# A change to a kernel

A Trainium2 kernel in Tile for eight cores. Each change is traced through the code before it is run; then its result is given, and at the end why.

## The inputs

From the reference program:

~~~python
D_MODEL = 1024
BATCH = 1
SEQ = 512
DEPTH = 2
HEAD_DIM = 64
RET_HEADS = 4
RET_DK = 64
RET_DV = 128
DIL_HEADS = 4
SB_HEADS = 4
MIX_WIDTH = RET_HEADS * RET_DV + DIL_HEADS * HEAD_DIM + SB_HEADS * HEAD_DIM
IN_SIZES = (RET_HEADS * RET_DK, RET_HEADS * RET_DK, RET_HEADS * RET_DV, RET_HEADS * RET_DV,
            DIL_HEADS * HEAD_DIM, DIL_HEADS * HEAD_DIM, DIL_HEADS * HEAD_DIM,
            SB_HEADS * HEAD_DIM, SB_HEADS * HEAD_DIM, SB_HEADS * HEAD_DIM)
IN_WIDTH = sum(IN_SIZES)
D_FF = 2816
BLOCK = 128
RET_CHUNK = 128
WINDOWS = (128, 512, 2048)
DILATIONS = (1, 4, 16)
ROPE_THETA = 10000.0
ALPHA = (2.0 * DEPTH) ** 0.25
BETA = (8.0 * DEPTH) ** -0.25
LN_EPS = 1e-5
GN_EPS = 1e-6
FFN_RES = 0.5
N_MOD = 9
kernel_name = 'hybrid_retention_dilated_stickbreak_macaron'
_drawn_inputs = setup_float32
def setup_float32(seed: int = 0) -> dict:
    key = jax.random.key(0)
    ks = jax.random.split(key, 16)
    f32 = jnp.float32
    nrm = lambda k, shape, scale: jax.random.normal(k, shape, f32) * scale
    return {
        'x': nrm(ks[0], (BATCH, SEQ, D_MODEL), 1.0),
        'c': nrm(ks[1], (BATCH, D_MODEL), 1.0),
        'w_ada': nrm(ks[2], (DEPTH, D_MODEL, N_MOD * D_MODEL), 0.3 * D_MODEL ** -0.5),
        'b_ada': nrm(ks[3], (DEPTH, N_MOD * D_MODEL), 0.01),
        'ln_gain': 1.0 + nrm(ks[4], (DEPTH, 3, D_MODEL), 0.01),
        'ln_bias': nrm(ks[5], (DEPTH, 3, D_MODEL), 0.01),
        'ffn1_w_gate': nrm(ks[6], (DEPTH, D_MODEL, D_FF), D_MODEL ** -0.5),
        'ffn1_w_up': nrm(ks[7], (DEPTH, D_MODEL, D_FF), D_MODEL ** -0.5),
        'ffn1_w_down': nrm(ks[8], (DEPTH, D_FF, D_MODEL), BETA * D_FF ** -0.5),
        'w_in': nrm(ks[9], (DEPTH, D_MODEL, IN_WIDTH), D_MODEL ** -0.5),
        'w_out': nrm(ks[10], (DEPTH, MIX_WIDTH, D_MODEL), BETA * MIX_WIDTH ** -0.5),
        'ffn2_w_gate': nrm(ks[11], (DEPTH, D_MODEL, D_FF), D_MODEL ** -0.5),
        'ffn2_w_up': nrm(ks[12], (DEPTH, D_MODEL, D_FF), D_MODEL ** -0.5),
        'ffn2_w_down': nrm(ks[13], (DEPTH, D_FF, D_MODEL), BETA * D_FF ** -0.5),
    }
def setup_float32(seed=0):
    import zlib
    import numpy as np
    out = dict(_drawn_inputs(seed))
    spreads = {}
    factors = {'b_ada': 5.388}
    for name, (base, spread) in spreads.items():
        noise = np.random.default_rng([zlib.crc32(name.encode()), seed]).standard_normal(out[name].shape)
        drawn = base * np.exp(spread * noise) if base else spread * noise
        out[name] = __import__('jax').numpy.asarray(drawn.astype(out[name].dtype))
    for name, factor in factors.items():
        out[name] = (out[name] * factor).astype(out[name].dtype)
    return out
def setup_inputs():
    return {k: jnp.asarray(v).astype(jnp.bfloat16) for k, v in setup_float32(0).items()}
~~~

## The kernel

This version passes the check below. Parts that the changes do not touch are left out, as marked.

~~~python
import math
import numpy as np
import ml_dtypes
from concourse import bass, mybir
BF = mybir.dt.bfloat16
F32 = mybir.dt.float32
U32 = mybir.dt.uint32
I32 = mybir.dt.int32
ACT = mybir.ActivationFunctionType
ALU = mybir.AluOpType
G = [list(range(8))]
DEPTH, D, KT, FFC = 2, 1024, 8, 352
ALPHA = (2.0 * DEPTH) ** 0.25
NEG = -1.0e30
FFT = [(0, 128), (128, 128), (256, 96)]
AX = ("core_a", "core_b", "hbm")
def input_shard_spec():
    return {
        "ffn1_w_gate": (None, None, AX),
        "ffn1_w_up": (None, None, AX),
        "ffn1_w_down": (None, AX, None),
        "ffn2_w_gate": (None, None, AX),
        "ffn2_w_up": (None, None, AX),
        "ffn2_w_down": (None, AX, None),
    }
# ... lines 26 to 47 left out
        for H in range(2):
# ... lines 49 to 51 left out
    retm = np.zeros((2, 128, 6, 128), np.float32)
# ... lines 53 to 75 left out
        retm=retm.reshape(256, 768).astype(bf), sbm=sbm.reshape(256, 768).astype(bf),
# ... lines 77 to 80 left out
def kernel(tc, ins, outs):
# ... lines 82 to 88 left out
    with contextlib.ExitStack() as st:
        E = st.enter_context
        cp = E(tc.sbuf_pool(name="const", bufs=1))
        ov = E(tc.sbuf_pool(name="ov", bufs=1))
        wk = E(tc.sbuf_pool(name="work", bufs=1))
# ... lines 94 to 97 left out
        xs = ov.tile([128, 4, 1024], BF, name="xs", offset=36864)
# ... lines 99 to 103 left out
        def mm_tile(shape, name="mm", dt=F32):
            return pm.tile(shape, dt, name=name, tag="mm")
        nc.scalar.preload_act_table_set("natural_log_exp_and_others")
        cst = cp.tile([128, 4, 128], BF, name="cst_s")
        nc.scalar.dma_start(out=cst[:].rearrange("p a b -> p (a b)"), in_=tabs["cst"][:, :])
        ident, perm, ones_d, ones_v = (cst[:, i, :] for i in range(4))
        c8 = cp.tile([8, 128], BF, name="c8")
        nc.scalar.dma_start(out=c8[:], in_=c_in[:, :].rearrange("o (k p) -> (o k) p", p=128))
        lnp = cp.tile([96, 128], BF, name="lnp")
        nc.scalar.dma_start(out=lnp[0:48, :], in_=ins["ln_gain"].rearrange("l s (k p) -> (l s k) p", p=128))
        nc.scalar.dma_start(out=lnp[48:96, :], in_=ins["ln_bias"].rearrange("l s (k p) -> (l s k) p", p=128))
        bad = cp.tile([72, 2, 128], BF, name="bad")
        nc.scalar.dma_start(out=bad[:], in_=b_ada.rearrange("l (g p) -> g l p", p=128))
        queue = []
        def piece(nbytes, fn, run=1024):
            queue.append((nbytes / 360e3 * (2.3 if run < 512 else 1.0), fn))
        issued = []
        def dep_on(ins, on):
            tc.add_manual_dep(ins, on.name, mybir.DependencyInfo(mybir.DependencyClass.Sync, mybir.DependencyReason.DATA), reason="pace")
        def pump(budget, after=None, deep=3):
            first = True
            while queue and budget > 0:
                us, fn = queue.pop(0)
                budget -= us
                d = fn().ins
                if after is not None and first:
                    dep_on(d, after)
                if len(issued) >= deep:
                    dep_on(d, issued[-deep])
                issued.append(d)
                first = False
        wt = {}
        def load_wa(nm, l, c0, n, off):
            t = ov.tile([128, KT, n, 128], BF, name=f"wa_{nm}", offset=off)
            wt[nm] = t
            src = w_ada[l].rearrange("(k p) c -> p k c", p=128)
            for k0 in range(0, KT, 4):
                piece(128 * 4 * n * 256, lambda k0=k0: nc.sync.dma_start(
                    out=t[:, k0:k0 + 4].rearrange("p k t c -> p k (t c)"),
                    in_=src[:, k0:k0 + 4, bass.ds(pid * (128 * n) + c0, 128 * n)]))
        W = {}
        def load_ffn(l, n):
# ... lines 146 to 148 left out
            wg = pl.tile([128, KT, FFC], BF, name=f"wg{l}{n}", **of(0))
            wu = pl.tile([128, KT, FFC], BF, name=f"wu{l}{n}", **of(5632))
            wd = pl.tile([128, 3, D], BF, name=f"wd{l}{n}", **of(11264))
# ... lines 152 to 159 left out
        def load_mix(l):
            wi = ov.tile([128, KT, 768], BF, name="wi0", offset=45056) if l == 0 else cp.tile([128, KT, 768], BF, name="wi1")
# ... lines 162 to 167 left out
            wo = ov.tile([128, 2, D], BF, name="wo0", offset=57344) if l == 0 else cp.tile([128, 2, D], BF, name="wo1")
            W[f"mix{l}"] = (wi, wo)
            def tail():
                piece(128 * 2048, lambda: nc.sync.dma_start(out=wo[:, 0, :], in_=w_out[l, bass.ds(head * 128, 128), :]))
                piece(64 * 2048, lambda: nc.sync.dma_start(out=wo[0:64, 1, :], in_=w_out[l, bass.ds(head * 64 + 512, 64), :]))
                piece(64 * 2048, lambda: nc.sync.dma_start(out=wo[64:128, 1, :], in_=w_out[l, bass.ds(head * 64 + 768, 64), :]))
            return tail
        xo = cp.tile([64, 1024], BF, name="xo")
        load_wa("a", 0, 0, 3, 0)
        def load_x(b0, b1):
            piece(128 * (b1 - b0) * 2048, lambda: nc.sync.dma_start(
                out=xs[:, b0:b1, :], in_=x[0, b0 * 128:b1 * 128, :].rearrange("(b p) d -> p b d", p=128)))
# ... lines 180 to 195 left out
        ktab = cp.tile([128, 2, 512], BF, name="ktab_s")
        qtab = cp.tile([128, 2, 2, 128], BF, name="qtab_s")
        retm = cp.tile([128, 768], BF, name="retm_s")
        sbm = cp.tile([128, 768], BF, name="sbm_s")
        lnc = cp.tile([128, 768], F32, name="lnc_s")
        def table(tl, nm, base, nb):
            piece(nb, lambda: nc.sync.dma_start(out=tl, in_=tabs[nm][bass.ds(base * 128, 128), :]))
# ... lines 203 to 217 left out
        cst2 = cst[:].rearrange("p a b -> p (a b)")
        def warm(n):
            if n:
                pw = mm_tile([128, 512], "pw")
                for _ in range(n):
                    nc.tensor.matmul(pw[:], lhsT=ident, rhs=cst2, start=True, stop=True)
        def tr(out_ap, in_ap):
            nc.tensor.transpose(out_ap, in_ap, ident[0:in_ap.shape[0], 0:in_ap.shape[0]])
# ... lines 226 to 228 left out
        cT = cp.tile([128, 8], F32, name="cT")
        nc.vector.tensor_copy(out=cT[:], in_=pc[:])
        cth = cp.tile([128, 8], F32, name="cth")
        nc.scalar.activation(cth[:], cT[:], ACT.Exp, scale=-1.0)
        nc.scalar.activation(cth[:], cth[:], ACT.Ln, bias=1.0)
        nc.scalar.activation(cth[:], cth[:], ACT.Exp, scale=-1.0)
        nc.vector.tensor_tensor(out=cth[:], in0=cth[:], in1=cT[:], op=ALU.mult)
        cond = cp.tile([128, 8], BF, name="cond")
        nc.vector.tensor_copy(out=cond[:], in_=cth[:])
        def small():
            tr(pt[:, 8:104], lnp[:])
            tr(pt[:, 104:176], bad[:, 0, :])
            tr(pt[:, 176:248], bad[:, 1, :])
            nc.vector.tensor_copy(out=lnT[:].rearrange("p a b c -> p (a b c)"), in_=pt[:, 8:104])
            nc.vector.tensor_copy(out=badT[:].rearrange("p a b -> p (a b)"), in_=pt[:, 104:248])
        lnT = cp.tile([128, 2, 6, 8], F32, name="lnT")
        badT = cp.tile([128, 2, 72], F32, name="badT")
        mod = cp.tile([128, 2, 72], F32, name="mod")
        mod1 = cp.tile([128, 2, 72], F32, name="mod1")
        EXTRA = []
        SENT = []
        def ada(nm, parts, ride=True):
            n = sum(wt[w].shape[2] for w, _, _ in parts)
            pa = mm_tile([128, 512], "pa")
            o = 0
            for w, _, _ in parts:
                for t in range(wt[w].shape[2]):
                    for k in range(KT):
                        nc.tensor.matmul(pa[:, o:o + 1], lhsT=wt[w][:, k, t, :], rhs=cond[:, k:k + 1], start=(k == 0), stop=(k == KT - 1))
                    o += 1
            loc = cp.tile([128, n], F32, name=f"loc{nm}")
            nc.vector.tensor_copy(out=loc[:], in_=pa[:, 0:n])
            gat = cp.tile([128, 8, n], F32, name=f"gat{nm}")
            if ride:
                EXTRA.append((gat, loc))
            else:
                with tc.collective(replica_groups=G, shared_outs=[gat[:]], sems=1) as cc:
                    (recv,) = cc.sems
                    inc = cc.remote_dma_broadcast_einops(gat[:], loc[:], remote_sem=recv, repeat="R p f -> S p R f")
                    SENT.append(tc.keep_in_program_order(nc.gpsimd.nop()).ins)
                    cc.wait_inc(recv, inc, acquire=[gat[:]])
            yield
            o = 0
            for w, l, g0 in parts:
                per = wt[w].shape[2]
                ng = 8 * per
                nc.vector.tensor_tensor(
                    out=mod[:, l, g0:g0 + ng].rearrange("p (r t) -> p r t", r=8), in0=gat[:, :, o:o + per],
                    in1=badT[:, l, g0:g0 + ng].rearrange("p (r t) -> p r t", r=8), op=ALU.add)
                nc.vector.tensor_scalar(out=mod1[:, l, g0:g0 + ng], in0=mod[:, l, g0:g0 + ng], scalar1=1.0, scalar2=None, op0=ALU.add)
                o += per
        def mcol(t, l, n):
            return t[:, l, n * 8:(n + 1) * 8]
        hT = {}
        def xt(H):
            px = [mm_tile([128, 4, 2, 128], "px", BF) for _ in range(2)]
            for cc_ in range(2):
                for k in range(KT):
                    tr(px[k % 2][:, k // 2, cc_, :], xs[:, 2 * H + cc_, k * 128:(k + 1) * 128])
                if cc_ == 0:
                    yield
            yield
            hT[H] = wk.tile([128, 8, KT, 32], BF, name=f"hT{H}", tag=f"hT{H}")
            for k in range(KT):
                o = hT[H][:, :, k, :].rearrange("p r (c i) -> p c r i", c=2)
                i_ = px[k % 2][:, k // 2].rearrange("p c (r i) -> p c r i", r=8)
                if k % 2:
                    nc.scalar.activation(o, i_, ACT.Identity, scale=mcol(mod1, 0, 1)[:, k:k + 1], bias=mcol(mod, 0, 0)[:, k:k + 1])
                else:
                    nc.vector.tensor_scalar(out=o, in0=i_, scalar1=mcol(mod1, 0, 1)[:, k:k + 1],
                                            scalar2=mcol(mod, 0, 0)[:, k:k + 1], op0=ALU.mult, op1=ALU.add)
        xA, xB = xt(0), xt(1)
        next(xA)
# ... lines 302 to 304 left out
        pump(sum(us for us, _ in upfront) - 1e-3, after=SENT[-1], deep=4)
        small()
        next(xA)
        for _ in first:
            pass
        for _ in xA:
            pass
        xa = {}
        def own_x():
            pxo = mm_tile([128, KT, 64], "pxo", BF)
            for k in range(KT):
                tr(pxo[:, k, :], xo[:, k * 128:(k + 1) * 128])
            for H in range(2):
                xa[H] = wk.tile([128, KT, 32], F32, name=f"xa{H}", tag=f"xa{H}")
                nc.vector.tensor_scalar(out=xa[H][:], in0=pxo[:, :, 32 * H:32 * H + 32], scalar1=ALPHA, scalar2=None, op0=ALU.mult)
        gate = {}
        hA, hB, xg, xb = {}, {}, {}, {}
        def vecs(l, sidx):
            n = 3 * sidx
            gt = cp.tile([128, 8], F32, name=f"gate{l}{sidx}")
            nc.vector.tensor_scalar(out=gt[:], in0=mcol(mod1, l, n + 2), scalar1=(1.0 if sidx == 1 else 0.5), scalar2=None, op0=ALU.mult)
            gate[l, sidx] = gt
        def lnvecs(l, sidx):
            li = l * 3 + sidx
            gn, bs = lnT[:, 0, li, :], lnT[:, 1, li, :]
            last = l == DEPTH - 1 and sidx == 2
            a = cp.tile([128, 8], F32, name=f"hA{li}")
            b = cp.tile([128, 8], F32, name=f"hB{li}")
            hA[li], hB[li] = a, b
            if last:
                nc.vector.tensor_copy(out=a[:], in_=gn)
                nc.vector.tensor_copy(out=b[:], in_=bs)
                return
            l2, s2 = (l, sidx + 1) if sidx < 2 else (l + 1, 0)
            sh, sc1 = mcol(mod, l2, 3 * s2), mcol(mod1, l2, 3 * s2 + 1)
            nc.vector.tensor_tensor(out=a[:], in0=gn, in1=sc1, op=ALU.mult)
            nc.vector.tensor_tensor(out=b[:], in0=bs, in1=sc1, op=ALU.mult)
            nc.vector.tensor_tensor(out=b[:], in0=b[:], in1=sh, op=ALU.add)
            g2 = cp.tile([128, 8], F32, name=f"xg{li}")
            b2 = cp.tile([128, 8], F32, name=f"xb{li}")
            nc.vector.tensor_scalar(out=g2[:], in0=gn, scalar1=ALPHA, scalar2=None, op0=ALU.mult)
            nc.vector.tensor_scalar(out=b2[:], in0=bs, scalar1=ALPHA, scalar2=None, op0=ALU.mult)
            xg[li], xb[li] = g2, b2
        vecs(0, 0)
        def rstd_of(ps, n, eps, nm, mid=None):
            v = wk.tile([128, n], F32, name=f"ln_{nm}", tag=f"ln_{nm}")[:]
            m = ps[:, 0, :]
            q = wk.tile([128, n], F32, name=f"lq_{nm}", tag=f"lq_{nm}")
            y = wk.tile([128, n], F32, name=f"ly_{nm}", tag=f"ly_{nm}")
            nc.scalar.activation(q[:], ps[:, 0, :], ACT.Square)
            nc.vector.scalar_tensor_tensor(out=v, in0=ps[:, 1, :], scalar=eps, in1=q[:], op0=ALU.add, op1=ALU.subtract)
            nc.vector.tensor_scalar(out=v, in0=v, scalar1=eps, scalar2=None, op0=ALU.max)
            nc.scalar.activation(q[:], v, ACT.Ln)
            nc.scalar.activation(y[:], q[:], ACT.Exp, scale=-0.5)
            if mid is not None:
                mid(m)
            return m, y[:]
        def exchange(dst, src, mid=None, **kw):
            with tc.collective(replica_groups=G, shared_outs=[dst], sems=1) as cc:
                (recv,) = cc.sems
                inc = cc.remote_dma_broadcast_einops(dst, src, remote_sem=recv, **kw)
                SENT.append(tc.keep_in_program_order(nc.gpsimd.nop()).ins)
                if mid is not None:
                    with tc.issue_after(SENT[-1]):
                        mid()
                cc.wait_inc(recv, inc, acquire=[dst])
        def exchange2(shapes, nm, srcs):
            dst = [wk.tile(sh, BF, name=f"{nm}{j}", tag=f"{nm}{j}") for j, sh in enumerate(shapes)]
            ex = [EXTRA.pop()] if EXTRA else []
            outs_ = [d[:] for d in dst] + [g[:] for g, _ in ex]
            with tc.collective(replica_groups=G, shared_outs=outs_, sems=2 + len(ex)) as cc:
                incs = [cc.remote_dma_broadcast_einops(d[:], s_, remote_sem=sem, rearrange="R p S f -> S p R f")
                        for d, s_, sem in zip(dst, srcs, cc.sems)]
                incs += [cc.remote_dma_broadcast_einops(g[:], l_[:], remote_sem=cc.sems[2], repeat="R p f -> S p R f") for g, l_ in ex]
                SENT.append(tc.keep_in_program_order(nc.gpsimd.nop()).ins)
                for d, inc, sem in zip(outs_, incs, cc.sems):
                    cc.wait_inc(sem, inc, acquire=[d])
            return dst
        def bc(ap, n):
            return ap.unsqueeze(2).to_broadcast([128, 8, n])
        RV = {}
        def gated(o, ps, l, sidx, k0, n):
            t = o.shape[3]
            g = gate[l, sidx][:, k0:k0 + n].unsqueeze(2).to_broadcast([128, n, 8 * t]).rearrange("p k (r t) -> p k r t", r=8)
            return nc.vector.tensor_tensor(out=o.rearrange("p r k t -> p k r t"), in0=ps.rearrange("p k (r t) -> p k r t", r=8), in1=g, op=ALU.mult)
        def post(l, sidx, H):
            mixer, recv = sidx == 1, RV[H]
            li = l * 3 + sidx
            ps = pz.tile([128, KT, 32], F32, name="pzs", tag="z")
            if not mixer:
                pv_ = ps[:].rearrange("p (a j b) t -> p j a (b t)", a=2, j=2)
                for j in range(2):
                    for r in range(8):
                        nc.tensor.matmul(pv_[:, j], lhsT=ident, rhs=recv[j][:, r, :].rearrange("p (a f) -> p a f", a=2), start=(r == 0), stop=(r == 7))
            else:
                for hf in range(2):
                    for c_ in range(2):
                        for j in range(4):
                            nc.tensor.matmul(ps[:, 4 * hf:4 * hf + 4, c_ * 16:(c_ + 1) * 16], lhsT=ident,
                                             rhs=recv[hf][:, 2 * j + c_, :].rearrange("p (k i) -> p k i", k=4), start=(j == 0), stop=(j == 3))
            zz = wk.tile([128, KT, 2, 32], BF, name="zz", tag=f"zz{H}")
            nc.vector.tensor_tensor(out=zz[:, :, 0, :], in0=ps[:], in1=xa[H][:], op=ALU.add)
            nc.vector.tensor_tensor(out=zz[:, :, 1, :], in0=zz[:, :, 0, :], in1=zz[:, :, 0, :], op=ALU.mult)
            yield
            pst = pz.tile([128, 2, 32], F32, name="pst", tag="s")
            for k in range(KT):
                nc.tensor.matmul(pst[:].rearrange("p a t -> p (a t)"), lhsT=ones_d, rhs=zz[:, k].rearrange("p a t -> p (a t)"), start=(k == 0), stop=(k == KT - 1))
            t2 = wk.tile([128, 2, KT, 32], F32, name="t2", tag=f"t2{H}")
            def mid(m):
                nc.vector.tensor_tensor(out=t2[:, 0], in0=zz[:, :, 0, :], in1=m.unsqueeze(1).to_broadcast([128, KT, 32]), op=ALU.subtract)
                nc.vector.tensor_tensor(out=t2[:, 1], in0=t2[:, 0], in1=bc(hA[li], 32), op=ALU.mult)
            m, r = rstd_of(pst, 32, 1e-5, f"d{H}", mid)
            yield
            rb = r.unsqueeze(1).to_broadcast([128, KT, 32])
            nc.vector.tensor_tensor(out=t2[:, 1], in0=t2[:, 1], in1=rb, op=ALU.mult)
            hs = wk.tile([128, KT, 32], BF, name="hs", tag=f"hs{H}")
            nc.vector.tensor_tensor(out=hs[:], in0=t2[:, 1], in1=bc(hB[li], 32), op=ALU.add)
            if l == DEPTH - 1 and sidx == 2:
                yield
                hk = [(0, 4), (4, 8)] if H == 1 else [(0, 8)]
                ogs, oss = [], []
                for n_, (k0, k1) in enumerate(hk):
                    w_ = (k1 - k0) * 128
                    po = pm.tile([32, KT, 128], BF, name="po", tag="mm")
                    for k in range(k0, k1):
                        tr(po[:, k - k0, :], hs[:, k, :])
                    os_ = wk.tile([32, w_], BF, name=f"os{n_}", tag=f"os{H}{n_}")
                    src_ = po[:, 0:k1 - k0, :].rearrange("p a b -> p (a b)")
                    if n_ == 0:
                        nc.vector.tensor_copy(out=os_[:], in_=src_)
                    else:
                        nc.scalar.copy(os_[:], src_)
                    ogs.append(ov.tile([32, 8, w_], BF, name=f"og{H}{n_}", offset=(45056, 61440)[H] + 8192 * n_))
                    oss.append(os_)
# ... lines 439 to 442 left out
                for o, (k0, k1) in zip(ogs, hk):
                    for c_ in range(2):
                        b = 2 * H + c_
                        eng = nc.sync if c_ == 0 else nc.scalar
                        eng.dma_start(out=out[0, b * 128:(b + 1) * 128, k0 * 128:k1 * 128].rearrange("(r i) d -> i r d", r=8), in_=o[16 * c_:16 * c_ + 16])
                return
            nh = wk.tile([128, 8, KT, 32], BF, name=f"hT{H}", tag=f"hT{H}")
            nxa = wk.tile([128, KT, 32], F32, name="nxa", tag=f"xa{H}")
            exchange(nh[:].rearrange("p r k t -> p r (k t)"), hs[:].rearrange("p k t -> p (k t)"), repeat="R p f -> S p R f")
            hT[H] = nh
            xa[H] = nxa
            yield
            nc.vector.tensor_tensor(out=t2[:, 0], in0=t2[:, 0], in1=rb, op=ALU.mult)
            nc.vector.tensor_tensor(out=nxa[:], in0=t2[:, 0], in1=bc(xg[li], 32), op=ALU.mult)
            nc.vector.tensor_tensor(out=nxa[:], in0=nxa[:], in1=bc(xb[li], 32), op=ALU.add)
        def ffn(l, sidx, H):
            wg, wu, wd = W[f"ffn{l}{1 if sidx == 0 else 2}"]
            h = hT[H]
            act = wk.tile([128, 3, 256], BF, name="act", tag=f"act{H}")
            for m, (m0, mw) in enumerate(FFT):
                pgu = [mm_tile([128, 256], "pgu") for _ in range(2)]
                for gi, w in enumerate((wg, wu)):
                    for k in range(KT):
                        nc.tensor.matmul(pgu[gi][0:mw], lhsT=w[:, k, m0:m0 + mw], rhs=h[:, :, k, :], start=(k == 0), stop=(k == KT - 1))
                    if gi == 0:
                        th = wk.tile([128, 256], F32, name="th", tag="th", bufs=2)
                        nc.scalar.activation(th[0:mw], pgu[0][0:mw], ACT.Exp, scale=-1.0)
                        nc.scalar.activation(th[0:mw], th[0:mw], ACT.Ln, bias=1.0)
                        nc.scalar.activation(th[0:mw], th[0:mw], ACT.Exp, scale=-1.0)
                        yield
                nc.vector.tensor_tensor(out=th[0:mw], in0=th[0:mw], in1=pgu[0][0:mw], op=ALU.mult)
                nc.vector.tensor_tensor(out=act[0:mw, m, :], in0=th[0:mw], in1=pgu[1][0:mw], op=ALU.mult)
                yield
            ys = [wk.tile([128, 8, 4, 32], BF, name=f"ys{j}", tag=f"ys{H}{j}") for j in range(2)]
            pys = [mm_tile([128, 2, 256], "py") for _ in range(4)]
            def down(b, ms):
                for k in (2 * b, 2 * b + 1):
                    for m in ms:
                        mw = FFT[m][1]
                        nc.tensor.matmul(pys[b][:, k % 2, :], lhsT=wd[0:mw, m, k * 128:(k + 1) * 128], rhs=act[0:mw, m, :],
                                         start=(m == 0 and k % 2 == 0), stop=(m == 2 and k % 2 == 1))
            def evac(b):
                o = ys[b % 2][:, :, b // 2 * 2:b // 2 * 2 + 2, :]
                if b % 2:
                    gated(o, pys[b][:], l, sidx, 2 * b, 2)
                    return
                for kk in range(2):
                    nc.scalar.activation(o[:, :, kk, :], pys[b][:, kk, :].rearrange("p (r t) -> p r t", r=8),
                                         ACT.Copy, scale=gate[l, sidx][:, 2 * b + kk:2 * b + kk + 1])
            down(0, (0, 1))
            down(1, (0, 1))
            yield
            down(2, (0, 1))
            for b in range(3):
                down(b, (2,))
                evac(b)
            yield
            down(3, (0, 1, 2))
            evac(3)
            yield
            RV[H] = exchange2([[128, 8, 128]] * 2, f"rv{H}", [y[:].rearrange("p r k t -> p r (k t)") for y in ys])
        qret = cp.tile([128, 2, 128], BF, name="qret")
        qdil = cp.tile([128, 2, 128], BF, name="qdil")
        qsb = cp.tile([128, 2, 128], BF, name="qsb")
        nc.gpsimd.memset(qret[:], 0.0)
        nc.gpsimd.memset(qdil[:], 0.0)
        nc.gpsimd.memset(qsb[:], 0.0)
        kT1 = cp.tile([128, 4, 128], BF, name="kT1")
        kT2 = cp.tile([128, 4, 128], BF, name="kT2")
        vT = cp.tile([128, 4, 256], BF, name="vT")
        def mix(l, H):
            wi, wo = W[f"mix{l}"]
            ho = hT[H]
            hv = ho[:].rearrange("p r k (c i) -> p k c r i", c=2)
            nk = 2 + 2 * H
            N = nk * 128
            ms = slice(0, 256) if H == 0 else slice(256, 768)
            b2 = slice(2 * H, 2 * H + 2)
            fl = lambda ap: ap.rearrange("p a b -> p (a b)")
            def proj(c0, own):
                p = mm_tile([128, 128 if own else 256], "pq")
                for k in range(KT):
                    nc.tensor.matmul(p[:], lhsT=wi[:, k, c0:c0 + 128], rhs=ho[:, :, k, bass.ds(ppar * 16, 16)] if own else hv[:, k],
                                     start=(k == 0), stop=(k == KT - 1))
                return p
            p = proj(128, False)
            nc.scalar.copy(fl(kT2[:, b2, :]), p[:])
            p = proj(192, True)
            nc.vector.tensor_copy(out=qsb[0:64, H, :], in_=p[0:64])
            yield
            hc = wk.tile([128, KT, 2, 128], BF, name="hc", tag="hc")
            for k4 in range(2):
                for c_ in range(2):
                    nc.vector.tensor_copy(out=hc[:, 4 * k4:4 * k4 + 4, c_, :].rearrange("p k (r i) -> p k r i", r=8), in_=hv[:, 4 * k4:4 * k4 + 4, c_])
            pk = proj(0, False)
            abk = wk.tile([128, 2, 256], BF, name="abk", tag="abk")
            for t in range(2):
                nc.vector.tensor_tensor(out=abk[:, t, :], in0=pk[:], in1=ktab[:, t, 256 * H:256 * H + 256], op=ALU.mult)
            pb = mm_tile([128, 512], "pb")
            nc.tensor.matmul(pb[:, 0:N], lhsT=ident, rhs=sbm[:, ms], start=True, stop=False)
            nc.tensor.matmul(pb[:, 0:N], lhsT=qsb[:, H, :], rhs=fl(kT2[:, 0:nk, :]), start=False, stop=True)
            kp = wk.tile([128, 512], F32, name="kp", tag="kp")
            sc = wk.tile([128, 520], F32, name="sc", tag="sc")
            nc.scalar.activation(kp[:, 0:N], pb[:, 0:N], ACT.Exp, scale=0.125)
            nc.scalar.activation(kp[:, 0:N], kp[:, 0:N], ACT.Ln, bias=1.0)
            nc.scalar.activation(kp[:, 0:N], kp[:, 0:N], ACT.Exp, scale=-1.0)
            yield
            pq = proj(512, True)
            abq = wk.tile([128, 2, 128], BF, name="abq", tag="abq")
            for t in range(2):
                nc.vector.tensor_tensor(out=abq[:, t, :], in0=pq[:], in1=qtab[:, t, H, :], op=ALU.mult)
            pr = mm_tile([128, 256], "pr")
            nc.tensor.matmul(pr[:], lhsT=ident, rhs=abk[:, 0, :], start=True, stop=False)
            nc.tensor.matmul(pr[:], lhsT=perm, rhs=abk[:, 1, :], start=False, stop=True)
            nc.scalar.copy(fl(kT1[:, b2, :]), pr[:])
            pg = proj(640, True)
            prq = mm_tile([128, 128], "prq")
            nc.tensor.matmul(prq[:], lhsT=ident, rhs=abq[:, 0, :], start=True, stop=False)
            nc.tensor.matmul(prq[:], lhsT=perm, rhs=abq[:, 1, :], start=False, stop=True)
            nc.vector.tensor_copy(out=qdil[64:128, H, :], in_=prq[64:128, :])
            nc.vector.tensor_copy(out=qret[0:64, H, :], in_=prq[0:64, :])
            nc.gpsimd.memset(sc[:, N:N + 1], 1.0)
            ea = wk.tile([128, 2, 512], BF, name="ea", tag="ea")
            def scan():
                nc.vector.tensor_tensor_scan(out=sc[:, 0:N][:, ::-1], data0=kp[:, 0:N][:, ::-1], data1=kp[:, 0:N][:, ::-1], initial=1.0, op0=ALU.mult, op1=ALU.bypass)
            def rest():
                nc.vector.tensor_tensor(out=fl(rw[:, 0:nk, :]), in0=fl(prs[:, 0:nk, :]), in1=retm[:, ms], op=ALU.mult)
                nc.vector.tensor_tensor(out=ea[:, 1, 0:N], in0=sc[:, 1:N + 1], in1=sc[:, 0:N], op=ALU.subtract)
            if H == 0:
                scan()
            yield
            pv = mm_tile([128, 2, 256], "pv")
            def vals(c_):
                for k in range(KT):
                    nc.tensor.matmul(pv[:, c_, :], lhsT=hc[:, k, c_, :], rhs=wi[:, k, 256:512], start=(k == 0), stop=(k == KT - 1))
            vals(0)
            yield
            pd = mm_tile([128, 512], "pd")
            nc.tensor.matmul(pd[:, 0:N], lhsT=qdil[:, H, :], rhs=fl(kT1[:, 0:nk, :]), start=True, stop=True)
            prs = mm_tile([128, 4, 128], "prs")
            for kb in range(nk):
                nc.tensor.matmul(prs[:, kb, :], lhsT=kT1[:, kb, :], rhs=qret[:, H, :], start=True, stop=True)
            rw = wk.tile([128, 4, 128], BF, name="rw", tag="rw")
            sm = wk.tile([128, 512], F32, name="sm", tag="sm")
            mx = wk.tile([128, 4], F32, name="mx", tag="mx")
            nc.vector.tensor_tensor_reduce(out=sm[:, 0:N], in0=pd[:, 0:N], in1=lnc[:, ms], scale=1.0, scalar=-3.0e38, op0=ALU.add, op1=ALU.max, accum_out=mx[:, 0:1])
            nc.vector.tensor_scalar(out=mx[:, 1:2], in0=mx[:, 0:1], scalar1=-1.0, scalar2=None, op0=ALU.mult)
            nc.scalar.activation(ea[:, 0, 0:N], sm[:, 0:N], ACT.Exp, bias=mx[:, 1:2], accum_out=mx[:, 2:3])
            if H == 0:
                rest()
            yield
            vals(1)
            nc.scalar.copy(fl(vT[:, b2, :]), fl(pv[:]))
            gth = wk.tile([128, 128], F32, name="gth", tag="gth")
            nc.scalar.activation(gth[:], pg[:], ACT.Exp, scale=-1.0)
            nc.scalar.activation(gth[:], gth[:], ACT.Ln, bias=1.0)
            nc.scalar.activation(gth[:], gth[:], ACT.Exp, scale=-1.0)
            yield
            if H == 1:
                scan()
                rest()
            nc.vector.reciprocal(mx[:, 3:4], mx[:, 2:3])
            dg = wk.tile([128, 128], BF, name="dg", tag="dg")
            nc.vector.tensor_scalar(out=dg[:], in0=ident, scalar1=mx[:, 3:4], scalar2=None, op0=ALU.mult)
            nc.vector.tensor_tensor(out=gth[:], in0=gth[:], in1=pg[:], op=ALU.mult)
            yield
            por = mm_tile([128, 128], "por")
            for kb in range(nk):
                nc.tensor.matmul(por[:], lhsT=vT[:, kb, 0:128], rhs=rw[:, kb, :], start=(kb == 0), stop=(kb == nk - 1))
            oo = wk.tile([128, 2, 128], BF, name="oo", tag="oo")
            nc.scalar.copy(oo[:, 0, :], por[:])
            nc.vector.tensor_tensor(out=oo[:, 1, :], in0=oo[:, 0, :], in1=oo[:, 0, :], op=ALU.mult)
            yield
            eT = [wk.tile([128, 4, 128], BF, name=f"eT{t}", tag=f"eT{t}") for t in range(2)]
            ps_ = mm_tile([128, 4, 128], "pes", BF)
            for kb in range(nk):
                tr(ps_[:, kb, :], ea[:, 1, kb * 128:(kb + 1) * 128])
            nc.vector.tensor_copy(out=fl(eT[1][:, 0:nk, :]), in_=fl(ps_[:, 0:nk, :]))
            pst = pz.tile([128, 2, 128], F32, name="pst", tag="s")
            nc.tensor.matmul(fl(pst[:]), lhsT=ones_v, rhs=fl(oo[:]), start=True, stop=True)
            m, r = rstd_of(pst, 128, 1e-6, "v")
            on = wk.tile([128, 128], F32, name="on", tag="on")
            nc.vector.tensor_tensor(out=on[:], in0=oo[:, 0, :], in1=m, op=ALU.subtract)
            nc.vector.tensor_tensor(out=on[:], in0=on[:], in1=gth[:], op=ALU.mult)
            mxT = wk.tile([128, 2, 128], BF, name="mxT", tag="mxT")
            nc.vector.tensor_tensor(out=mxT[:, 0, :], in0=on[:], in1=r, op=ALU.mult)
            pdt = mm_tile([128, 4, 128], "ped")
            for kb in range(nk):
                nc.tensor.matmul(pdt[:, kb, :], lhsT=ea[:, 0, kb * 128:(kb + 1) * 128], rhs=dg[:], start=True, stop=True)
            nc.scalar.copy(fl(eT[0][:, 0:nk, :]), fl(pdt[:, 0:nk, :]))
            yield
            for t in (1, 0):
                po = mm_tile([128, 128], "po")
                for kb in range(nk):
                    nc.tensor.matmul(po[:], lhsT=vT[:, kb, 128:256], rhs=eT[t][:, kb, :], start=(kb == 0), stop=(kb == nk - 1))
                if t == 1:
                    nc.vector.tensor_copy(out=mxT[64:128, 1, :], in_=po[64:128, :])
                else:
                    nc.scalar.copy(mxT[0:64, 1, :], po[0:64, :])
            yield
            ys = [wk.tile([128, 8, 4, 16], BF, name=f"ysm{j}", tag=f"ys{H}{j}") for j in range(2)]
            for k4 in range(2):
                py = mm_tile([128, 4, 128], "pyo")
                for kk in range(4):
                    k = 4 * k4 + kk
                    for t in range(2):
                        nc.tensor.matmul(py[:, kk, :], lhsT=wo[:, t, k * 128:(k + 1) * 128], rhs=mxT[:, t, :], start=(t == 0), stop=(t == 1))
                if k4 == 1:
                    gated(ys[1][:], py[:], l, 1, 4, 4)
                    continue
                for kk in range(4):
                    nc.scalar.activation(ys[0][:, :, kk, :], py[:, kk, :].rearrange("p (r t) -> p r t", r=8), ACT.Copy, scale=gate[l, 1][:, kk:kk + 1])
            RV[H] = exchange2([[128, 8, 64]] * 2, f"rv{H}", [y[:].rearrange("p r k t -> p r (k t)") for y in ys])
        END = object()
        def step(g, n=1):
            for _ in range(n):
                if next(g, END) is END:
                    return
        def drain(g):
            for _ in g:
                pass
        def body(l, sidx, H):
            return mix(l, H) if sidx == 1 else ffn(l, sidx, H)
        def weave(g, p, gaps):
            for n in gaps:
                step(g, n)
                step(p)
        seq = [(l, sidx) for l in range(DEPTH) for sidx in range(3)]
        def more(nm):
            if nm == "b":
                yield from ada("b", [("b", 0, 24)])
                vecs(0, 1), lnvecs(0, 0)
            elif nm == "c":
                yield from ada("c", [("c0", 0, 48)])
                vecs(0, 2), lnvecs(0, 1)
            elif nm == "e":
                yield from ada("e", [("c1", 1, 0)])
                vecs(1, 0), lnvecs(0, 2)
            else:
                yield from ada("d", [("d", 1, 24)])
                vecs(1, 1), vecs(1, 2), lnvecs(1, 0), lnvecs(1, 1), lnvecs(1, 2)
        def sent(us):
            pump(us, after=SENT[-1], deep=8)
        prev = None
        tail = None
        warm(4)
        for l, sidx in seq:
            gA = body(l, sidx, 0)
            pA, pB = post(l, sidx, 0), post(l, sidx, 1)
            if sidx == 1:
                weave(gA, prev, [3, 1, 1])
                sent(5.0)
                step(gA, 1)
                warm(6)
                step(gA, 2)
                warm(3)
                step(gA, 1)
                gB = mix(l, 1)
                step(gB, 1)
                if l == 0:
                    mc = more("c")
                    step(mc)
                drain(gA)
                sent(4.6)
                drain(prev)
                weave(gB, pA, [1])
                step(gB, 1)
                if l == 0:
                    drain(mc)
                weave(gB, pA, [0, 1])
                sent(5.5)
                step(gB, 3)
                warm(7)
                drain(pA)
                tail, prev = gB, pB
                continue
            if sidx == 2:
                for _ in range(3):
                    step(gA, 1)
                    step(tail, 1)
                step(gA, 1)
                drain(tail)
                sent(4.6)
                if l == 0:
                    me = more("e")
                weave(gA, prev, [1, 1, 1])
                step(gA, 1)
                if l == 0:
                    step(me)
                drain(gA)
                drain(prev)
                sent(4.6)
                warm(8)
            else:
                if prev is not None:
                    weave(gA, prev, [3, 1, 1])
                    drain(gA)
                    drain(prev)
                    sent(4.6)
                    if (l, sidx) == (1, 0):
                        drain(md)
                else:
                    step(gA, 4)
                    step(xB, 2)
                    drain(xB)
                    step(gA, 2)
                    own_x()
                    step(gA, 3)
                    mb = more("b")
                    step(mb)
                    drain(gA)
                    sent(6.3)
            gB = body(l, sidx, 1)
            step(gB, 2)
            if (l, sidx) == (0, 0):
                drain(mb)
            if (l, sidx) == (0, 2):
                drain(me)
            weave(gB, pA, [1])
            step(gB, 1)
            weave(gB, pA, [0, 1])
            step(gB, 1)
            if (l, sidx) == (0, 2):
                md = more("d")
                step(md)
            drain(gB)
            drain(pA)
            sent(5.8 if (l, sidx) == (0, 0) else 4.6)
            prev = pB
        warm(6)
        step(prev)
        step(prev)
        warm(9)
        drain(prev)
~~~

## The check

Each version is built for the chip and then run in the instruction-level simulator with its race detector on. The run must end, and the outputs must be finite and agree with the reference within bounds. A version can fail by a data race, a semaphore race, a deadlock, NaN or inf, wrong values, a read of memory that it has not written, or a refusal by the build. The simulator fills memory that was never written with NaN and refuses most reads of bytes that still belong to an earlier tile. Tile gives a tile its slot at its first write; tiles of one tag take their slots in the order in which the code first writes them, while other ready work may be reordered; a deadlock over slots is found when the kernel is built.

## Change 1, to the kernel above

~~~diff
--- before.py
+++ after.py
@@ -530,14 +530,11 @@
             p = proj(192, True)
             nc.vector.tensor_copy(out=qsb[0:64, H, :], in_=p[0:64])
             yield
-            hc = wk.tile([128, KT, 2, 128], BF, name="hc", tag="hc")
-            for k4 in range(2):
-                for c_ in range(2):
-                    nc.vector.tensor_copy(out=hc[:, 4 * k4:4 * k4 + 4, c_, :].rearrange("p k (r i) -> p k r i", r=8), in_=hv[:, 4 * k4:4 * k4 + 4, c_])
             pk = proj(0, False)
             abk = wk.tile([128, 2, 256], BF, name="abk", tag="abk")
             for t in range(2):
                 nc.vector.tensor_tensor(out=abk[:, t, :], in0=pk[:], in1=ktab[:, t, 256 * H:256 * H + 256], op=ALU.mult)
+            yield
             pb = mm_tile([128, 512], "pb")
             nc.tensor.matmul(pb[:, 0:N], lhsT=ident, rhs=sbm[:, ms], start=True, stop=False)
             nc.tensor.matmul(pb[:, 0:N], lhsT=qsb[:, H, :], rhs=fl(kT2[:, 0:nk, :]), start=False, stop=True)
@@ -546,7 +543,7 @@
             nc.scalar.activation(kp[:, 0:N], pb[:, 0:N], ACT.Exp, scale=0.125)
             nc.scalar.activation(kp[:, 0:N], kp[:, 0:N], ACT.Ln, bias=1.0)
             nc.scalar.activation(kp[:, 0:N], kp[:, 0:N], ACT.Exp, scale=-1.0)
-            yield
+            nc.gpsimd.memset(sc[:, N:N + 1], 1.0)
             pq = proj(512, True)
             abq = wk.tile([128, 2, 128], BF, name="abq", tag="abq")
             for t in range(2):
@@ -555,27 +552,22 @@
             nc.tensor.matmul(pr[:], lhsT=ident, rhs=abk[:, 0, :], start=True, stop=False)
             nc.tensor.matmul(pr[:], lhsT=perm, rhs=abk[:, 1, :], start=False, stop=True)
             nc.scalar.copy(fl(kT1[:, b2, :]), pr[:])
+            yield
             pg = proj(640, True)
             prq = mm_tile([128, 128], "prq")
             nc.tensor.matmul(prq[:], lhsT=ident, rhs=abq[:, 0, :], start=True, stop=False)
             nc.tensor.matmul(prq[:], lhsT=perm, rhs=abq[:, 1, :], start=False, stop=True)
             nc.vector.tensor_copy(out=qdil[64:128, H, :], in_=prq[64:128, :])
             nc.vector.tensor_copy(out=qret[0:64, H, :], in_=prq[0:64, :])
-            nc.gpsimd.memset(sc[:, N:N + 1], 1.0)
+            gth = wk.tile([128, 128], F32, name="gth", tag="gth")
+            nc.scalar.activation(gth[:], pg[:], ACT.Exp, scale=-1.0)
+            nc.scalar.activation(gth[:], gth[:], ACT.Ln, bias=1.0)
+            nc.scalar.activation(gth[:], gth[:], ACT.Exp, scale=-1.0)
             ea = wk.tile([128, 2, 512], BF, name="ea", tag="ea")
             def scan():
                 nc.vector.tensor_tensor_scan(out=sc[:, 0:N][:, ::-1], data0=kp[:, 0:N][:, ::-1], data1=kp[:, 0:N][:, ::-1], initial=1.0, op0=ALU.mult, op1=ALU.bypass)
-            def rest():
-                nc.vector.tensor_tensor(out=fl(rw[:, 0:nk, :]), in0=fl(prs[:, 0:nk, :]), in1=retm[:, ms], op=ALU.mult)
-                nc.vector.tensor_tensor(out=ea[:, 1, 0:N], in0=sc[:, 1:N + 1], in1=sc[:, 0:N], op=ALU.subtract)
             if H == 0:
                 scan()
-            yield
-            pv = mm_tile([128, 2, 256], "pv")
-            def vals(c_):
-                for k in range(KT):
-                    nc.tensor.matmul(pv[:, c_, :], lhsT=hc[:, k, c_, :], rhs=wi[:, k, 256:512], start=(k == 0), stop=(k == KT - 1))
-            vals(0)
             yield
             pd = mm_tile([128, 512], "pd")
             nc.tensor.matmul(pd[:, 0:N], lhsT=qdil[:, H, :], rhs=fl(kT1[:, 0:nk, :]), start=True, stop=True)
@@ -588,36 +580,34 @@
             nc.vector.tensor_tensor_reduce(out=sm[:, 0:N], in0=pd[:, 0:N], in1=lnc[:, ms], scale=1.0, scalar=-3.0e38, op0=ALU.add, op1=ALU.max, accum_out=mx[:, 0:1])
             nc.vector.tensor_scalar(out=mx[:, 1:2], in0=mx[:, 0:1], scalar1=-1.0, scalar2=None, op0=ALU.mult)
             nc.scalar.activation(ea[:, 0, 0:N], sm[:, 0:N], ACT.Exp, bias=mx[:, 1:2], accum_out=mx[:, 2:3])
-            if H == 0:
-                rest()
-            yield
-            vals(1)
-            nc.scalar.copy(fl(vT[:, b2, :]), fl(pv[:]))
-            gth = wk.tile([128, 128], F32, name="gth", tag="gth")
-            nc.scalar.activation(gth[:], pg[:], ACT.Exp, scale=-1.0)
-            nc.scalar.activation(gth[:], gth[:], ACT.Ln, bias=1.0)
-            nc.scalar.activation(gth[:], gth[:], ACT.Exp, scale=-1.0)
-            yield
+            nc.vector.tensor_tensor(out=gth[:], in0=gth[:], in1=pg[:], op=ALU.mult)
+            nc.vector.tensor_tensor(out=fl(rw[:, 0:nk, :]), in0=fl(prs[:, 0:nk, :]), in1=retm[:, ms], op=ALU.mult)
             if H == 1:
                 scan()
-                rest()
-            nc.vector.reciprocal(mx[:, 3:4], mx[:, 2:3])
-            dg = wk.tile([128, 128], BF, name="dg", tag="dg")
-            nc.vector.tensor_scalar(out=dg[:], in0=ident, scalar1=mx[:, 3:4], scalar2=None, op0=ALU.mult)
-            nc.vector.tensor_tensor(out=gth[:], in0=gth[:], in1=pg[:], op=ALU.mult)
+            nc.vector.tensor_tensor(out=ea[:, 1, 0:N], in0=sc[:, 1:N + 1], in1=sc[:, 0:N], op=ALU.subtract)
+            for c_ in range(2):
+                pv = mm_tile([128, 256], "pv")
+                for k in range(KT):
+                    nc.tensor.matmul(pv[:], lhsT=hv[:, k, c_], rhs=wi[:, k, 256:512], start=(k == 0), stop=(k == KT - 1))
+                    if c_ == 0 and k == 5:
+                        yield
+                nc.scalar.copy(vT[:, 2 * H + c_, :], pv[:])
             yield
             por = mm_tile([128, 128], "por")
             for kb in range(nk):
                 nc.tensor.matmul(por[:], lhsT=vT[:, kb, 0:128], rhs=rw[:, kb, :], start=(kb == 0), stop=(kb == nk - 1))
             oo = wk.tile([128, 2, 128], BF, name="oo", tag="oo")
             nc.scalar.copy(oo[:, 0, :], por[:])
-            nc.vector.tensor_tensor(out=oo[:, 1, :], in0=oo[:, 0, :], in1=oo[:, 0, :], op=ALU.mult)
-            yield
+            nc.scalar.activation(oo[:, 1, :], por[:], ACT.Square)
             eT = [wk.tile([128, 4, 128], BF, name=f"eT{t}", tag=f"eT{t}") for t in range(2)]
             ps_ = mm_tile([128, 4, 128], "pes", BF)
             for kb in range(nk):
                 tr(ps_[:, kb, :], ea[:, 1, kb * 128:(kb + 1) * 128])
+            nc.vector.reciprocal(mx[:, 3:4], mx[:, 2:3])
+            dg = wk.tile([128, 128], BF, name="dg", tag="dg")
+            nc.vector.tensor_scalar(out=dg[:], in0=ident, scalar1=mx[:, 3:4], scalar2=None, op0=ALU.mult)
             nc.vector.tensor_copy(out=fl(eT[1][:, 0:nk, :]), in_=fl(ps_[:, 0:nk, :]))
+            yield
             pst = pz.tile([128, 2, 128], F32, name="pst", tag="s")
             nc.tensor.matmul(fl(pst[:]), lhsT=ones_v, rhs=fl(oo[:]), start=True, stop=True)
             m, r = rstd_of(pst, 128, 1e-6, "v")
@@ -625,7 +615,6 @@
             nc.vector.tensor_tensor(out=on[:], in0=oo[:, 0, :], in1=m, op=ALU.subtract)
             nc.vector.tensor_tensor(out=on[:], in0=on[:], in1=gth[:], op=ALU.mult)
             mxT = wk.tile([128, 2, 128], BF, name="mxT", tag="mxT")
-            nc.vector.tensor_tensor(out=mxT[:, 0, :], in0=on[:], in1=r, op=ALU.mult)
             pdt = mm_tile([128, 4, 128], "ped")
             for kb in range(nk):
                 nc.tensor.matmul(pdt[:, kb, :], lhsT=ea[:, 0, kb * 128:(kb + 1) * 128], rhs=dg[:], start=True, stop=True)
@@ -639,6 +628,7 @@
                     nc.vector.tensor_copy(out=mxT[64:128, 1, :], in_=po[64:128, :])
                 else:
                     nc.scalar.copy(mxT[0:64, 1, :], po[0:64, :])
+            nc.vector.tensor_tensor(out=mxT[:, 0, :], in0=on[:], in1=r, op=ALU.mult)
             yield
             ys = [wk.tile([128, 8, 4, 16], BF, name=f"ysm{j}", tag=f"ys{H}{j}") for j in range(2)]
             for k4 in range(2):
@@ -690,36 +680,38 @@
             gA = body(l, sidx, 0)
             pA, pB = post(l, sidx, 0), post(l, sidx, 1)
             if sidx == 1:
-                weave(gA, prev, [3, 1, 1])
+                weave(gA, prev, [4, 1])
+                step(gA, 1)
+                step(prev)
                 sent(5.0)
+                warm(2)
                 step(gA, 1)
-                warm(6)
-                step(gA, 2)
-                warm(3)
-                step(gA, 1)
-                gB = mix(l, 1)
-                step(gB, 1)
                 if l == 0:
                     mc = more("c")
                     step(mc)
+                else:
+                    warm(2)
+                step(gA, 1)
+                warm(3)
+                step(gA, 1)
+                warm(3)
+                gB = mix(l, 1)
                 drain(gA)
                 sent(4.6)
-                drain(prev)
-                weave(gB, pA, [1])
+                weave(gB, pA, [2, 1])
                 step(gB, 1)
                 if l == 0:
                     drain(mc)
-                weave(gB, pA, [0, 1])
+                step(pA)
                 sent(5.5)
-                step(gB, 3)
-                warm(7)
+                step(gB, 2)
+                drain(prev)
+                warm(4)
                 drain(pA)
                 tail, prev = gB, pB
                 continue
             if sidx == 2:
-                for _ in range(3):
-                    step(gA, 1)
-                    step(tail, 1)
+                weave(gA, tail, [1, 1, 1])
                 step(gA, 1)
                 drain(tail)
                 sent(4.6)
~~~

### Trace

1. The diff, hunk by hunk.
 - Hunk 1: tile `hc` and its four copies go; a yield follows `abk`.
 - Hunk 2: the yield after `kp` goes; the gpsimd memset of `sc[:, N:N+1]` moves up.
 - Hunk 3: a yield follows the `kT1` copy; `gth` (tag "gth") moves up; `rest()`, `vals()` and the two-half `pv` go.
 - Hunk 4: the `gth` product, `rw`, `ea[:, 1]` and two `pv` tiles of [128, 256] (tag "mm") come inline, with a yield at `k == 5`; `oo[:, 1]` becomes a ScalarE Square; `dg` moves.
 - Hunks 5 and 6: the `mxT[:, 0, :]` write moves after `po`.
 - Hunk 7: the driver for `sidx == 1` is reordered (`gA`, `prev`, `mc`, `gB`, `pA`, warm counts), and the `tail` loop becomes a `weave`.

2. Hunk 1, does anything still read `hc`? Its only reader was `vals`, now gone. The replacement is `lhsT=hv[:, k, c_]`, shape [128, 8, 16], which is 128 columns with r stepping 256 elements and i stepping 1. The partition is dim 0 alone, and the later dims are element steps inside the row of `ho` (8*8*32 = 2048 elements), so the Trainium skill's SBUF rule on operand partitions is kept. K is 128, M is 128, and the output is 256 fp32 columns, 1 KiB of one bank.

3. Hunk 2: `sc[:, N:N+1]` is written before `scan()` writes `sc[:, 0:N]`, and both come before `ea[:, 1, 0:N]` reads `sc[:, 1:N+1]`. For H=0, N=256, so the columns read are 0..256; for H=1, N=512, columns 0..512 of 520. All of them are covered. The operand is SBUF, which gpsimd may write.

4. Hunk 3: `gth` is made from `pg` in segment 4, and the product `in1=pg[:]` follows in segment 5, so `pg` lives over one yield. `gth` has one PSUM input and one SBUF input, legal for VectorE. `rw` is allocated before the inlined product that writes it, and `prs` has its `nk` blocks by then.

5. Hunk 4: does a yield inside the `pv` accumulation let another group clear its bits? The group with `c_ == 0` runs k = 0..5, yields, then runs k = 6, 7. Matmuls traced in the gap go to other tiles, and two live tiles never share a bank, so a `start=True` elsewhere clears another bank. `vT[:, 2 * H + c_, :]` covers the same blocks 2H and 2H+1 as `b2`. Square reads `por` in PSUM and writes bf16 SBUF; it now squares the unrounded value, which is a rounding-size difference. `mx[:, 2:3]` is produced in segment 5, before `reciprocal` in segment 7, and `dg` is read in segment 8.

6. Hunks 5 and 6: `mxT[:, 0, :]` reads `on` and `r` one yield later. Posts use the tags with `d0` and `d1`, not `v`, so `ly_v` is not reused in between. All parts of `mxT` read by `wo` matmuls are written first: [64:128, 1], [0:64, 1], [:, 0].

7. Segments of the new `mix`: S1 kT2/qsb, S2 abk, S3 kp/kT1, S4 prq/gth, S5 pd..pv k=5, S6 rest of pv, S7 por, S8 pst, S9 po, S10 exchange2. Driver for (0, 1): `weave(gA, prev, [4, 1])` runs S1–S4, prev segment 1, S5, prev segment 2. Then come S6 and prev segment 3, which sets `hT[1]`. `gB` first steps later, so `ho = hT[1]` is the new tile.

8. Is the weight load of "c" traced before `step(mc)`? As in the old order, `sent(5.0)` is the last pump before `step(mc)` and nothing pumped earlier is removed, so the queue is at the same place. `step(mc)` runs `ada` to its one yield and appends to `EXTRA`; `drain(gA)` reaches `exchange2`, which pops it and fills `gat`. That part holds.

9. Next: `weave(gB, pA, [2, 1])`, with `def weave(g, p, gaps): for n in gaps: step(g, n); step(p)`. Trip one: `gB` S1, S2, then `pA` segment 1 (`RV[0]` exists since `gA` is drained; `zz` is built; yield). Trip two: `gB` S3, then `pA` segment 2. Only after that do `step(gB, 1)` and `if l == 0: drain(mc)` come.

10. What does `pA` segment 2 need? With l=0 and sidx=1, `li = l * 3 + sidx` = 1. It calls `rstd_of(pst, 32, 1e-5, f"d{H}", mid)`, whose `if mid is not None: mid(m)` runs immediately, and `mid` evaluates `bc(hA[li], 32)`, which is `hA[1]`.

11. Who puts key 1 into `hA`? Only `hA[li], hB[li] = a, b` in `lnvecs`. The calls are `lnvecs(0, 0)` in "b" (key 0), `lnvecs(0, 1)` in "c" (key 1), `lnvecs(0, 2)` in "e", and l=1 in "d". The call in "c" stands after `yield from ada("c", ...)`, so one `step(mc)` stops before it, and only `drain(mc)` reaches it.

12. Could an unseen line set it? `hA` is made as `{}` after the omitted setup lines, and the only later omission lies in the last branch of `post`, for l=1 and sidx=2. `ada` and `lnvecs` show their relevant lines. `hA` is a plain dict, so `hA[1]` raises KeyError while the kernel is being traced.

13. Check against the old driver: `weave(gB, pA, [1])` gave `pA` segment 1 only, then `drain(mc)`, then `weave(gB, pA, [0, 1])` ran segments 2 and 3. The old order had `hA[1]` ready; the new one moves segment 2 ahead of it. For l=1 key 4 is set by "d", drained at (1, 0), so only l=0 is affected.

14. Remaining places. `drain(prev)` now comes after `gB` S6, before `pB` reads `xa[1]`; its `t21` and `d1` tiles are untouched by `pA`, which uses `t20` and `d0`. `tail` has S7–S10 left: three weave steps, then `drain(tail)` runs the exchange before `prev` reads `RV[1]`.

15. Weighing: the memory, engine and ordering questions closed. The missing `hA[1]` is met during tracing on every schedule, before any instruction is simulated, so the build should stop with a lookup error at `pA`'s second step in layer 0, and no run should take place.

Verdict before the run: the build refuses it (chance of passing: 4 in 100).

### Result

The version was refused by the build.

~~~text
AssertionError: matmul: the stationary operand (lhsT) lowers to [[2048, 128], [256, 8], [1, 16]], which must be a [K, M] pattern with exactly one free dimension (got 3 dims including the partition dim); slice or rearrange lhsT so its free dims merge (the compiler back end: "RHS AP can only have one free dimension")
~~~

## Trying a fix

The build stops at `lhsT=hv[:, k, c_]`, which change 1 put in place of `hc[:, k, c_, :]`. `hv[:, k, c_]` leaves r and i of each row of `ho`. A row holds 8*8*32 = 2048 elements, r steps 8*32 = 256 eight times and i steps 1 sixteen times: [[2048, 128], [256, 8], [1, 16]]. Since 256 is not 16, r and i cannot merge, and this stationary operand may have one free dimension. Step 2 checked only partitions and size. The repair must supply 128 adjacent columns per block; only the packed `hc` gives them, as `vT` needs all 128 tokens in one output. `hv` as `rhs` in `proj` passed before. Behind it stands the fault of steps 9 to 13: `hA[1]` is read before `drain(mc)` sets it, so that drain moves ahead of `pA`'s second step.

~~~diff
--- before.py
+++ after.py
@@ -531,4 +531,8 @@
             nc.vector.tensor_copy(out=qsb[0:64, H, :], in_=p[0:64])
             yield
+            hc = wk.tile([128, KT, 2, 128], BF, name="hc", tag="hc")
+            for k4 in range(2):
+                for c_ in range(2):
+                    nc.vector.tensor_copy(out=hc[:, 4 * k4:4 * k4 + 4, c_, :].rearrange("p k (r i) -> p k r i", r=8), in_=hv[:, 4 * k4:4 * k4 + 4, c_])
             pk = proj(0, False)
             abk = wk.tile([128, 2, 256], BF, name="abk", tag="abk")
@@ -589,5 +593,5 @@
                 pv = mm_tile([128, 256], "pv")
                 for k in range(KT):
-                    nc.tensor.matmul(pv[:], lhsT=hv[:, k, c_], rhs=wi[:, k, 256:512], start=(k == 0), stop=(k == KT - 1))
+                    nc.tensor.matmul(pv[:], lhsT=hc[:, k, c_, :], rhs=wi[:, k, 256:512], start=(k == 0), stop=(k == KT - 1))
                     if c_ == 0 and k == 5:
                         yield
@@ -699,8 +703,10 @@
                 drain(gA)
                 sent(4.6)
-                weave(gB, pA, [2, 1])
+                weave(gB, pA, [2])
                 step(gB, 1)
                 if l == 0:
                     drain(mc)
+                step(pA)
+                step(gB, 1)
                 step(pA)
                 sent(5.5)
~~~

`hc[:, k, c_, :]` has one free dimension of 128, and its 4096 bytes per partition fitted the passing version. `gB` writes `hc` only after `gA` is drained, so one buffer serves. `drain(mc)` now sets `hA[1]` before `pA`'s second step, after the exchange that fills `gat`. What remains is the reordered driver: `pg` and the split `pv` group hold "mm" slots over a yield, and the left-out slot count is likely enough. That leaves a modest risk. Chance of passing: 86 in 100.

The patched version passed the check.

The pass confirms that with `hc` as the stationary operand and `drain(mc)` moved, the build ends and the values agree; it was not run on a chip, and the two repairs, the packed operand and the moved drain, were not tried apart. The patch cures the fault and gives up the removal of the copies. "Step 2 checked only partitions and size" is false: it also gave the steps. "must supply 128 adjacent columns" is stricter than the message, which asks for one free dimension: evenly spaced columns have one too, and another packed copy of `hv` would serve as well as `hc`.

## Why change 1 failed

The rule comes from the message: a stationary operand (outside `perf_mode=DoubleRow`, which takes a 3D AP) has one free dimension, so what a slice leaves must merge. Before the change the `tensor_copy` packing protected this matmul, while `hv` served `proj` as the moving operand, which had passed. The second rule is Python's: a dict key must be set before it is read during tracing. The old driver kept to it by running `drain(mc)` between the first and second steps of `pA`.

On a chip. The build refuses this version, so no program exists and nothing reaches a chip.

The trace in hindsight. The forecast was right, but by a wrong cause for this message. Step 2 held the deciding operand and closed it: "SBUF rule on operand partitions is kept". That is true, but it does not settle whether the free dimensions merge. Step 15 is false at "the memory, engine and ordering questions closed", at "is met during tracing on every schedule", and at "should stop with a lookup error": the assertion came in `gA`'s fifth segment, so the lookup was never reached. The `hA[1]` fault of steps 9 to 13 follows from the printed lines, but no run showed its KeyError; the patched version lacks it, since `drain(mc)` precedes the second step of `pA`.

To carry over. When a change drops a packing copy and feeds a rearranged view straight to a matmul as `lhsT` (without `perf_mode=DoubleRow`), write out its steps and counts and check that the free dimensions merge into one; a view accepted as `rhs` does not show this.
